# A change to a kernel

A Trainium2 kernel in raw Bass. Each change is traced through the code before it is run; then its result is given, and at the end why.

## The inputs

From the reference program:

~~~python
D_MODEL = 1024
BATCH = 1
SEQ = 256
DEPTH = 2
CHUNK = 64
N_MIXERS = 2
N_ATTN_LAYERS = (DEPTH + 1) // 2
N_REC_LAYERS = DEPTH // 2
N_HEADS = 16
HEAD_DIM = D_MODEL // N_HEADS
LEFT_CHUNKS = 8
BAND_CHUNKS = LEFT_CHUNKS + 1
BAND = BAND_CHUNKS * CHUNK
MAX_REL_DIST = 128
N_REL = 2 * MAX_REL_DIST + 1
NEG_INF = -1e30
D_RNN = D_MODEL
N_RG_BLOCKS = 8
RG_BLOCK = D_RNN // N_RG_BLOCKS
CONV_WIDTH = 4
RG_C = 8.0
D_FF = 4 * D_MODEL
RMS_EPS = 1e-6
DEPTH_2 = 1
HEAD_DIM_2 = 64
ATTN_WIDTH = D_MODEL // 2
N_ATTN_HEADS = ATTN_WIDTH // HEAD_DIM_2
N_KV_HEADS = 2
KV_WIDTH = N_KV_HEADS * HEAD_DIM_2
WINDOW = 128
BLOCK = 128
ROPE_THETA = 500000.0
ROTARY_DIM = HEAD_DIM_2 // 4
POOL_WINDOWS = (2, 4, 8, 16)
N_POOL_GROUPS = len(POOL_WINDOWS)
POOL_WIDTH = D_MODEL // 2
POOL_GROUP_WIDTH = POOL_WIDTH // N_POOL_GROUPS
MIX_WIDTH = ATTN_WIDTH + POOL_WIDTH
IN_WIDTH = ATTN_WIDTH + 2 * KV_WIDTH + POOL_WIDTH
D_FF_2 = 2816
EPS = 1e-6
_drawn_inputs = setup_inputs
def setup_inputs(seed=0):
    out = dict(first_inputs(seed))
    for name, value in second_inputs(seed + 1).items():
        if name != "x":
            out[name + "_2"] = value
    return out
def setup_inputs(seed=0):
    import zlib
    import numpy as np
    out = dict(_drawn_inputs(seed))
    spreads = {}
    factors = {'rec_b_ga': 28.226,
     'rec_b_gx': 8.0,
     'rec_b_o': 4.418,
     'sink_logits_2': 30.501,
     'ffn2_norm_2': 3.067}
    for name, (base, spread) in spreads.items():
        noise = np.random.default_rng([zlib.crc32(name.encode()), seed]).standard_normal(out[name].shape)
        drawn = base * np.exp(spread * noise) if base else spread * noise
        out[name] = jnp.asarray(drawn.astype(out[name].dtype))
    for name, factor in factors.items():
        out[name] = (out[name] * factor).astype(out[name].dtype)
    return out
~~~

## The kernel

This version passes the check below. Parts that the changes do not touch are left out, as marked.

~~~python
from dataclasses import dataclass, field
import numpy as np
import concourse.bass as bass
from concourse import mybir
F32 = mybir.dt.float32
F32R = mybir.dt.float32r
BF16 = mybir.dt.bfloat16
ACT = mybir.ActivationFunctionType
ALU = mybir.AluOpType
P = 128
S = 256
T = S // P
D = 1024
KB = D // P
# ... lines 15 to 28 left out
RING = 3
RAW = 6
LOOK = RING - 1
HALF = D // 2
VECTORS = [("norm_mix0", 8), ("norm_mlp0", 8), ("norm_mix1", 8), ("norm_mlp1", 8), ("norm_final", 8),
# ... lines 34 to 39 stand in the diff
    n0: int
    nu: int
    pairs: int
    g0: int
    @property
    def each(self):
        return self.nu + 1
# ... lines 47 to 52 stand in the diff
        return self.n0 + self.each * (p + 2) - 2 if p < self.pairs - 1 else self.n0 + self.each * self.pairs - 1
N_V, N_QK, N_WO = 0, 4, 12
FM0 = Ffn(M0, 16, 1, 16, 0)
N_REC, N_RO = 48, 56
FM1 = Ffn(M1, 60, 1, 16, 16)
FF1 = Ffn(F1, 92, 2, 11, 32)
N_MIX, N_OUT = 125, 130
FF2 = Ffn(F2, 134, 2, 11, 43)
TOTAL = 167
G_NU2 = 32
def bcast(ap, *dims):
    return bass.AP(tensor=ap.tensor, offset=ap.offset, ap=[list(ap.ap[0])] + [list(d) for d in dims])
def pair(ap):
    return ap.rearrange("p (b s) -> p b s", b=2)
def r32(ap):
    return ap.bitcast(F32)
def build(nc, A, out):
    def sb(name, shape, dt=F32):
        return nc.alloc_sbuf_tensor(name, shape, dt)[tuple(slice(None) for _ in shape)]
    raw = [sb(f"raw{i}", [P, PIECE]) for i in range(RAW)]
# ... lines 73 to 79 stand in the diff
    zeros = sb("zeros", [P, P], BF16)
# ... lines 81 to 86 stand in the diff
    cols = sb("cols", [P, ncols])
    extra = sb("extra", [P, 4 * KB])
    gate_w = sb("gate_w", [P, 2, KB, P])
    pool_w = sb("pool_w", [P, PG, P])
    tiny = sb("tiny", [P, 6, 4])
    sink = sb("sink", [P, HEADS_2])
    vbuf = sb("v", [P, T, D])
    work_bytes = 47 * 1024
    work = nc.alloc_sbuf_tensor("work", [P, work_bytes // 4], F32)
    bank = [nc.alloc_psum_tensor(f"bank{i}", [P, 512], F32)[:, :] for i in range(8)]
    acc = [[bank[0], bank[1]], [bank[2], bank[3]]]
    def at(kib, *shape):
        n, o = int(np.prod(shape)), int(kib * 256)
        assert (o + n) * 4 <= work_bytes, (kib, shape)
        v = work[:, o:o + n]
        if len(shape) == 1:
            return v
        names = "abcd"[:len(shape)]
        return v.rearrange(f"p ({' '.join(names)}) -> p {' '.join(names)}", **dict(zip(names, shape)))
# ... lines 106 to 112 left out
    sem = nc.alloc_semaphore
    landed = [sem(f"landed{i}") for i in range(RAW)]
    hi_done, lo_done, used = sem("hi_done"), sem("lo_done"), sem("used")
    x_in = [sem(f"x_in{t}") for t in range(T)]
    vec_in = [sem(f"vec_in{g}") for g in range(2)]
    in_rel, in_bias, in_gate_a, in_gate_x, in_pool_w, in_sink, in_b_o, in_norm_final, in_norm_last, \
        in_rope, in_mats, in_mask2, in_pool_m = (sem(f"in_{n}") for n in (
            "rel", "bias", "gate_a", "gate_x", "pool_w", "sink", "b_o", "norm_final", "norm_last", "rope", "mats",
            "mask2", "pool_m"))
    er_out, out_done = sem("er_out"), sem("out_done")
    consts = sem("consts")
    vec_turned, cols_done = sem("vec_turned"), sem("cols_done")
    acc_done, h_added, ss_done = sem("acc_done"), sem("h_added"), sem("ss_done")
    turned, xhi_done, xlo_done = sem("turned"), sem("xhi_done"), sem("xlo_done")
    ss_both, var_done, rstd_done, diag_done, spread_done, rms_done = (sem(n) for n in (
# ... lines 128 to 135 stand in the diff
    conv_pad, x_left, y_left, conv_first, conv_tap, gates_done, r_done, ig_done, nt_done, bx_done = (sem(n) for n in (
        "conv_pad", "x_left", "y_left", "conv_first", "conv_tap", "gates_done", "r_done", "ig_done", "nt_done",
        "bx_done"))
    a_done, sq_done, m_done, mult_done, b_dve, b_pool, hs_done, y_done, o_done, xT_read, h_bo = (sem(n) for n in (
        "a_done", "sq_done", "m_done", "mult_done", "b_dve", "b_pool", "hs_done", "y_done", "o_done", "xT_read",
        "h_bo"))
    mix_left, pc_closed, pc_left, pool_d, d_left, k_rot, v_turned, v2_done = (sem(n) for n in (
        "mix_left", "pc_closed", "pc_left", "pool_d", "d_left", "k_rot", "v_turned", "v2_done"))
    kc_done, k2_done, qcos_done, q_rot, qsin_done, q2_done, pool_y = (sem(n) for n in (
        "kc_done", "k2_done", "qcos_done", "q_rot", "qsin_done", "q2_done", "pool_y"))
    last_h, last_ss, last_sum, last_var, last_root, last_r, last_hn, last_left, last_right = (sem(n) for n in (
# ... lines 147 to 171 left out
    assert len(pieces) == TOTAL
    vec_rows = at(0, 2, P)
    VEC_ROWS = [P, ncols - P]
# ... lines 175 to 187 stand in the diff
    er_dram = nc.dram_tensor("er_scratch", [N_HEADS, ER], F32, kind="Internal").ap()
    BP = S + CONV - 1
    xb, xc, rr, nt = at(4, KB, BP), at(13, KB, S), at(21, KB, S), at(29, KB, S)
    ig, sq = [at(37 + i, S) for i in range(2)], [at(39 + i, S) for i in range(2)]
    bo = at(41, D)
    nf = at(8, D)
    q2, k2, v2 = at(24, 4, S), at(28, 4, S), vbuf[:, :, 0:P]
    cs_t, mats, mask2 = at(18, 2, S), at(20, 5, P), at(32, T, S)
    pcT, dT, pool_m = at(4, T, 4 * P), at(8, PG, S), at(36, T, PG, S)
    kv = at(12, 2 * S)
# ... lines 198 to 203 left out
    class Heads:
        def __init__(self, name, pairs, widths, q, k, v, masks, pt, pp, sinks):
# ... lines 206 to 210 left out
            self.qkhi, self.qklo, self.s, self.tm, self.nm, self.ex, self.tr, self.pt0, self.pt1, self.pv, self.rc, \
                self.oo = (sem(f"{name}_{k}") for k in ("qkhi", "qklo", "s", "tm", "nm", "ex", "tr", "pt0", "pt1",
                                                       "pv", "rc", "o"))
            if sinks:
                self.sd, self.es, self.sa = (sem(f"{name}_{k}") for k in ("sd", "es", "sa"))
# ... lines 216 to 220 left out
        def cut(self, t):
# ... lines 222 to 228 left out
    def rms_pair():
        return bcast(rms, [0, 2], [1, S])
# ... lines 231 to 234 left out
    def sync(e):
        for t in range(T):
            e.dma_start(h[:, t, :], A["x"][t * P:(t + 1) * P, :]).then_inc(x_in[t], 16)
        for n, src in enumerate(pieces):
            if n >= RAW:
                e.wait_ge(lo_done, n - RAW + 1)
            dst = raw[n % RAW].rearrange("p (k c) -> p k c", k=src.shape[1])
            e.dma_start(dst, src).then_inc(landed[n % RAW], 16)
        for t in range(T):
            for half, ready in enumerate((last_left, last_right)):
                here = slice(half * HALF, (half + 1) * HALF)
                e.wait_ge(ready, t + 1)
                e.dma_start(out[t * P:(t + 1) * P, here], res[:, t, here]).then_inc(out_done, 16)
# ... lines 248 to 250 left out
    def scalar(e):
        def hi(n):
            e.wait_ge(landed[n % RAW], 16 * (n // RAW + 1))
            if n >= RING:
                e.wait_ge(used, n - RING + 1)
            e.activation(w_hi[n % RING], raw[n % RAW], ACT.Copy).then_inc(hi_done, 1)
# ... lines 257 to 260 left out
        def square(j, half, t):
            if j:
                e.wait_ge(h_added, 4 * (j - 1) + 2 * half + t + 1)
            else:
                e.wait_ge(x_in[t], 16)
            i = 2 * half + t
            e.activation(junk[:, i, :], h[:, t, half * HALF:(half + 1) * HALF], ACT.Square,
                         accum_out=ssq[:, i:i + 1]).then_inc(ss_done, 1)
        def turn(j, later):
# ... lines 270 to 272 left out
                x_hi(j, k)
            hi(later)
            for t in range(T):
# ... lines 276 to 293 stand in the diff
                e.activation(at(4 * t, D), h[:, t, :], ACT.Square, accum_out=ssq2[:, t:t + 1]).then_inc(hn_ss, 1)
        def feed_forward(f):
            hi(f.n0 + LOOK)
            if f.nu == 2:
                hi(f.n0 + 1 + LOOK)
                if f.j == F1:
# ... lines 300 to 313 left out
        def split_qk(a, j):
            for x, xh in ((a.q, qk_home(j)[0][0]), (a.k, qk_home(j)[0][1])):
                if j >= 2:
                    e.wait_ge(a.s, 2 * j - 2)
                e.activation(xh, x[:, j, :], ACT.Copy).then_inc(a.qkhi, 1)
# ... lines 319 to 329 left out
        def copy_turned(a, j):
# ... lines 331 to 334 left out
            e.activation(a.pt[1][:, 0:n], bank[7][:, 0:n], ACT.Copy).then_inc(a.pt1, 1)
        def heads_to_xT(slot, dst, k):
            e.wait_ge(oT_turned, k + 1)
            e.activation(xT_hi[:, 2 * slot:2 * slot + 2, :], pair(dst), ACT.Copy).then_inc(mix_hi, 1)
# ... lines 339 to 346 left out
        for k in range(4, KB):
            x_hi(L0, k)
        hi(1)
        for half in range(2):
            for t in range(T):
                square(L0, half, t)
        e.wait_ge(sp_step, 2)
        e.activation(sp[2], sp[1], ACT.Exp).then_inc(sp_exp, 1)
        for n in (2, 3, 4):
# ... lines 356 to 362 stand in the diff
                e.activation(vbuf[:, t, half * 512:(half + 1) * 512], acc[t][half], ACT.Copy,
                             scale=rstd[:, t:t + 1]).then_inc(v_done, 1)
        hi(5)
# ... lines 366 to 394 left out
        def gates(n):
            dst = bank[n % 4]
# ... lines 397 to 438 left out
        def pc_leave(t):
            if t == 0:
                e.wait_ge(pc_closed, 1)
            else:
                e.wait_ge(used, N_MIX + 4)
            e.activation(pcT[:, t, :], pc_bank[t], ACT.Copy, scale=rstd[:, t:t + 1]).then_inc(pc_left, 1)
        def d_leave(p):
            e.wait_ge(pool_d, p + 1)
            e.activation(dT[:, 2 * p:2 * p + 2, :], pair(d_bank[p]), ACT.Copy).then_inc(d_left, 1)
        def pool_split(p, homes):
            e.wait_ge(pool_y, 2 * p + 2)
            if p:
                e.wait_ge(used, N_MIX + 5)
            for i in range(2):
                e.activation(homes[i], y_bank[p][:, i * S:(i + 1) * S], ACT.Copy,
# ... lines 454 to 457 left out
        for t in range(T):
            e.activation(v2[:, t, :], bank[7][:, t * P:(t + 1) * P], ACT.Copy).then_inc(v2_done, 1)
        hi(N_MIX + 4)
        e.wait_ge(q2_done, 1)
        split_qk(a2, 0)
# ... lines 463 to 469 stand in the diff
        exps(a2, 1)
        hi(N_OUT + 1)
        d_leave(0)
        d_leave(1)
        pool_split(0, [z_hi[:, 2, i * S:(i + 1) * S] for i in range(2)])
        pool_split(1, [xT_hi[:, 2 + i, :] for i in range(2)])
# ... lines 476 to 490 left out
        for t in range(T):
            for half in range(2):
                i = 2 * t + half
                e.wait_ge(last_h, i + 1)
# ... lines 495 to 497 left out
            e.activation(root[:, t:t + 1], var[:, t:t + 1], ACT.Sqrt).then_inc(last_root, 1)
            e.wait_ge(last_r, t + 1)
            e.wait_ge(last_hn, t + 1)
            e.activation(res[:, t, 0:HALF], hn[:, t, 0:HALF], ACT.Copy,
                         scale=rstd[:, t:t + 1]).then_inc(last_left, 1)
    def vector(e):
        def lo(n):
            e.wait_ge(hi_done, n + 1)
            e.tensor_tensor(w_lo[n % RING], raw[n % RAW], r32(w_hi[n % RING]), ALU.subtract).then_inc(lo_done, 1)
        def add(j, n_next, half, t):
            here = slice(half * HALF, (half + 1) * HALF)
            if (half, t) == (1, 1):
# ... lines 510 to 516 stand in the diff
            e.scalar_tensor_tensor(out=xT_lo[:, k, :], in0=turn_banks[j][k % 4][:, 0:S], scalar=gains[j][:, k:k + 1],
                                   in1=r32(xT_hi[:, k, :]), op0=ALU.mult, op1=ALU.subtract).then_inc(xlo_done, 1)
        def variance(j):
            e.wait_ge(ss_done, 4 * j + 4)
            e.tensor_tensor(var, ssq[:, 0:2], ssq[:, 2:4], ALU.add).then_inc(ss_both, 1)
            e.wait_ge(ss_both, j + 1)
            e.tensor_scalar(var, var, 1.0 / D, EPS, ALU.mult, ALU.add).then_inc(var_done, 1)
        def diags(j):
# ... lines 525 to 534 stand in the diff
                x_lo(j, k)
            for t in range(T):
                add(j, n_next, 1, t)
            for k in range(4, KB):
# ... lines 539 to 573 stand in the diff
            e.wait_ge(zhi_done, g_ + 1)
            e.wait_ge(z_f, g_ + 1)
            e.tensor_tensor(z_lo[:, s, :], z, r32(z_hi[:, s, :]), ALU.subtract).then_inc(zlo_done, 1)
# ... lines 577 to 583 stand in the diff
        def normed_variance():
            e.wait_ge(hn_ss, 2)
            e.tensor_scalar(var, ssq2, 1.0 / D, EPS, ALU.mult, ALU.add).then_inc(hn_var, 1)
        def both_rstds():
            e.wait_ge(hn_rstd, 1)
            e.wait_ge(hn_done, 2)
            e.tensor_tensor(rstd, rstd, rstd2, ALU.mult).then_inc(rstd_both, 1)
        def feed_forward(f):
            if f.j == F1:
                normed_h()
            lo(f.n0 + LOOK)
            if f.j == F1:
                normed_variance()
            if f.nu == 2:
                lo(f.n0 + 1 + LOOK)
# ... lines 599 to 606 stand in the diff
                n = f.ups(p)
                if n + LOOK < TOTAL:
                    lo(n + LOOK)
                if f.nu == 2:
# ... lines 611 to 614 left out
                if n + f.nu + LOOK < TOTAL:
                    lo(n + f.nu + LOOK)
# ... lines 617 to 621 left out
        def mask_and_max(a, j, hd):
# ... lines 623 to 625 left out
            for t in range(T):
                c = 2 * hd + t
                e.tensor_tensor_reduce(a.pp[hd][:, a.cut(t)], bank[4 + hd][:, a.cut(t)], a.masks(j, hd, t), 1.0, NEG,
                                       ALU.add, ALU.max, mx[:, c:c + 1]).then_inc(a.tm, 1)
# ... lines 630 to 664 left out
        def heads_to_xT(slot, dst, k):
            here = slice(2 * slot, 2 * slot + 2)
# ... lines 667 to 700 left out
        def qk_leave(m):
            to = (kT if m % 2 else qT)[:, m // 2 * 2:m // 2 * 2 + 2, :]
            e.wait_ge(used, N_QK + m + 1)
            e.scalar_tensor_tensor(out=to, in0=pair(bank[1 + m % 3]), scalar=1.0 if m % 2 else QSCALE,
                                   in1=rms_pair(), op0=ALU.mult, op1=ALU.mult).then_inc(qk_left, 1)
# ... lines 706 to 730 left out
        e.tensor_copy(er[0:N_HEADS, FAR:ER], bcast(table[0:N_HEADS, FAR:FAR + 1], [0, ER - FAR])).then_inc(er_far, 1)
        lo(5)
        spread(L0)
# ... lines 734 to 740 stand in the diff
        qk_leave(1)
        e.wait_ge(v_done, 4)
        e.wait_ge(bias_done, 1)
# ... lines 744 to 780 left out
        def conv(p):
            for n in (2 * p, 2 * p + 1):
                e.wait_ge(conv_first, n + 1)
                for tap in range(1, CONV):
                    if tap > 1:
                        e.wait_ge(conv_tap, 3 * n + tap - 1)
                    e.scalar_tensor_tensor(out=xc[:, n, :], in0=xb[:, n, tap:tap + S],
                                           scalar=col("conv_w", tap * KB + n), in1=xc[:, n, :], op0=ALU.mult,
                                           op1=ALU.add).then_inc(conv_tap, 1)
        def y_pair(p):
            e.wait_ge(used, N_REC + 4 + p + 1)
            e.tensor_tensor(xb[:, 2 * p:2 * p + 2, 0:S], pair(bank[[5, 6, 7, 4][p]]), rms_pair(),
                            ALU.mult).then_inc(y_left, 1)
        def scan(n):
# ... lines 795 to 801 left out
            e.tensor_tensor_scan(nt[:, n, :], rr[:, n, :], xc[:, n, :], 0.0, ALU.mult, ALU.add).then_inc(hs_done, 1)
        def mixed(p):
# ... lines 804 to 807 left out
            for n in (2 * p, 2 * p + 1):
                e.wait_ge(mix_hi, 4 + n + 1)
                e.tensor_tensor(xT_lo[:, n, :], xc[:, n, :], r32(xT_hi[:, n, :]),
                                ALU.subtract).then_inc(mix_lo, 1)
        e.wait_ge(ss_done, 4 * L1 + 4)
        e.tensor_scalar(xb[:, :, 0:CONV - 1], bcast(vec("b_in")[:, 0:1], [1, KB], [0, CONV - 1]), -1.0, None,
# ... lines 814 to 820 stand in the diff
            conv(p)
            x_pair(p + 1)
        lo(N_REC + 6)
# ... lines 824 to 826 left out
        for n in range(KB):
            e.wait_ge(sq_done, n + 1)
            e.scalar_tensor_tensor(out=nt[:, n, :], in0=sq[n % 2], scalar=1.0, in1=nt[:, n, :], op0=ALU.add,
# ... lines 830 to 851 left out
        def mix_leave(m, dst, scale=1.0):
# ... lines 853 to 855 left out
        def rope_q(i):
            e.wait_ge(mix_left, 2 + i)
            e.tensor_tensor(q2[:, 2 * i:2 * i + 2, :], pair(qf), two(cos), ALU.mult).then_inc(qcos_done, 1)
            e.wait_ge(q_rot, i + 1)
            e.wait_ge(k2_done, i + 1)
            e.tensor_tensor(pair(tq), pair(rot_bank[i]), two(sin), ALU.mult).then_inc(qsin_done, 1)
            e.wait_ge(qcos_done, i + 1)
            e.wait_ge(qsin_done, i + 1)
            e.tensor_tensor(q2[:, 2 * i:2 * i + 2, :], q2[:, 2 * i:2 * i + 2, :], pair(tq),
                            ALU.add).then_inc(q2_done, 1)
        def rope_k(g):
# ... lines 867 to 872 left out
            e.tensor_tensor(k2[:, 2 * g:2 * g + 2, :], two(tq[:, 0:S]), two(tq[:, S:2 * S]),
                            ALU.add).then_inc(k2_done, 1)
# ... lines 875 to 879 left out
                                       op1=ALU.subtract).then_inc(mix_lo, 1)
        def masks(j):
            for hd in range(2):
# ... lines 883 to 889 stand in the diff
        e.wait_ge(in_rope, 16)
        rope_k(0)
        mix_leave(1, pair(qf), QSCALE)
# ... lines 893 to 926 left out
        store_o(a2, 3)
        heads_to_xT(3, bank[4], 17)
        lo(FF2.n0)
# ... lines 930 to 935 stand in the diff
                    e.wait_ge(used, TOTAL)
# ... lines 937 to 944 stand in the diff
            e.wait_ge(last_ss, 2 * t + 2)
            if t:
                e.wait_ge(last_r, t)
            v = var[:, t:t + 1]
            e.tensor_tensor(v, ssq[:, 2 * t:2 * t + 1], ssq[:, 2 * t + 1:2 * t + 2], ALU.add).then_inc(last_sum, 1)
            e.wait_ge(last_sum, t + 1)
            e.tensor_scalar(v, v, 1.0 / D, EPS, ALU.mult, ALU.add).then_inc(last_var, 1)
            e.wait_ge(last_root, t + 1)
            e.reciprocal(rstd[:, t:t + 1], root[:, t:t + 1]).then_inc(last_r, 1)
            e.wait_ge(last_r, t + 1)
            e.wait_ge(last_hn, t + 1)
            e.tensor_scalar(res[:, t, HALF:], hn[:, t, HALF:], rstd[:, t:t + 1], None, ALU.mult).then_inc(last_right, 1)
    def gpsimd(e):
        def rstds(j):
            e.wait_ge(var_done, j + 1)
            e.tensor_tensor(rstd, var, minus_half, ALU.pow).then_inc(rstd_done, 1)
# ... lines 961 to 964 left out
        e.memset(ones, 1.0).then_inc(consts, 1)
# ... lines 966 to 977 left out
        e.memset(bias[0:CHUNK, :, 0:CHUNK], NEG).then_inc(bias_done, 1)
        e.dma_start(gate_w[:, 0], A["w_ga"].rearrange("n c e -> c n e")).then_inc(in_gate_a, 16)
# ... lines 980 to 986 stand in the diff
            e.wait_ge(x_left, p + 1)
            for n in (2 * p, 2 * p + 1):
                e.tensor_scalar(xc[:, n, :], xb[:, n, 0:S], col("conv_w", n), conv_bias[:, n:n + 1], ALU.mult,
                                ALU.add).then_inc(conv_first, 1)
# ... lines 991 to 1010 left out
        e.wait_ge(in_b_o, 16)
        e.wait_ge(turned, KB * L1 + KB)
# ... lines 1013 to 1019 stand in the diff
        e.tensor_tensor(rstd2, var, minus_half, ALU.pow).then_inc(hn_rstd, 1)
        e.dma_start(cs_t, A["rope"]).then_inc(in_rope, 16)
# ... lines 1022 to 1024 left out
        rstds(X2)
        rstds(F2)
        e.dma_start(nf, row_bcast(A["norm_last"], D)).then_inc(in_norm_last, 16)
    def tensor(e):
# ... lines 1029 to 1031 left out
        def u_block(n, k, dst):
            whi = w_hi[n % RING].rearrange("p (k c) -> p k c", k=KB)
            wlo = w_lo[n % RING].rearrange("p (k c) -> p k c", k=KB)
            for b in range(2):
                o, cut = dst[:, b * S:(b + 1) * S], slice(b * P, (b + 1) * P)
                e.matmul(o, whi[:, k, cut], xT_hi[:, k, :], start=(k == 0 and b == 0), stop=False,
                         skip_group_check=True)
                e.matmul(o, whi[:, k, cut], xT_lo[:, k, :], start=False, stop=False, skip_group_check=True)
# ... lines 1040 to 1049 stand in the diff
                    between[k]()
        def d_part(n, lhs, t, kks, halves, first=False, last=False):
            whi = w_hi[n % RING].rearrange("p (k c) -> p k c", k=2)
            wlo = w_lo[n % RING].rearrange("p (k c) -> p k c", k=2)
            for kk in kks:
                xhi, xlo = lhs(kk, t)
                for x, ws in ((xhi, (whi, wlo)), (xlo, (whi,))):
                    for w in ws:
                        for half in halves:
                            mm = e.matmul(acc[t][half], x, w[:, kk, half * 512:(half + 1) * 512],
# ... lines 1060 to 1062 left out
        def d_piece(n, lhs, first=False):
            split(n)
            d_part(n, lhs, 0, (0, 1), (0, 1), first)
            d_part(n, lhs, 1, (0, 1), (0, 1), first).then_inc(used, 1)
# ... lines 1067 to 1081 left out
        def closing(two, j, rest=None):
            n2, lhs2 = two
            split(n2)
            for t in range(T):
                d_part(n2, lhs2, t, (0, 1), (0,), last=True).then_inc(acc_done, 1)
# ... lines 1087 to 1090 left out
            d_part(n2, lhs2, 0, (0, 1), (1,), last=True).then_inc(acc_done, 1)
# ... lines 1092 to 1094 left out
            d_part(n2, lhs2, 1, (0, 1), (1,), last=True).then_inc(used, 1)
        def closing_tokens(one, two, closed):
            (n1, lhs1), (n2, lhs2) = one, two
# ... lines 1098 to 1138 stand in the diff
            one, two = ((f.down(x), from_z(x % f.bufs)) for x in (p - 1, p))
            z_ready(p - 1)
            split(one[0])
            if j_next is None:
                d_part(*one, 0, (0, 1), (0, 1))
                z_ready(p)
                split(two[0])
                d_part(*two, 0, (0, 1), (0, 1), last=True).then_inc(last_closed, 1)
                closing_tokens(one, two, last_closed)
            else:
# ... lines 1149 to 1151 left out
                closing(two, j_next, lambda: d_part(*one, 1, (0, 1), (1,)).then_inc(used, 1))
        def scores(a, j):
            (q_hi, k_hi), (q_lo, k_lo) = qk_home(j)
            e.wait_ge(a.qklo, 2 * j + 2)
            for hd in range(2):
# ... lines 1157 to 1159 left out
                for t in range(T):
                    dst, w, tok = bank[4 + hd][:, a.cut(t)], a.widths[t], slice(t * P, (t + 1) * P)
                    e.matmul(dst, q_hi[r, tok], k_hi[r, 0:w], start=True, stop=False)
                    e.matmul(dst, q_hi[r, tok], k_lo[r, 0:w], start=False, stop=False)
                    mm = e.matmul(dst, q_lo[r, tok], k_hi[r, 0:w], start=False, stop=True)
                mm.then_inc(a.s, 1)
# ... lines 1166 to 1175 left out
        def apply_weights(a, j):
# ... lines 1177 to 1180 left out
            for hd in range(2):
                for t in range(T):
                    mine = [(i, kt) for i, (tt, kt) in enumerate(a.tiles) if tt == t]
                    for m, (i, kt) in enumerate(mine):
                        cols_ = a.values(j, hd)[0]
                        o = (2 * hd + t) * P
                        mm = e.matmul(bank[6][:, o:o + cols_.stop - cols_.start], a.pt[hd][:, i * P:(i + 1) * P],
# ... lines 1188 to 1203 left out
        for i in range(2):
            e.wait_ge(xlo_done, KB * L0 + 2 * i + 2)
            d_piece(N_V + i, from_xT(i), first=(i == 0))
        one, two = (N_V + 2, from_xT(2)), (N_V + 3, from_xT(3))
        e.wait_ge(xlo_done, KB * L0 + KB)
# ... lines 1209 to 1211 left out
        d_part(*two, 0, (0, 1), (0, 1), last=True).then_inc(v_closed, 1)
        closing_tokens(one, two, v_closed)
        spread(L0)
        def qk_piece(m, steps=()):
            n, dst = N_QK + m, bank[1 + m % 3]
# ... lines 1217 to 1220 left out
            for k in range(KB):
                mm = u_block(n, k, dst)
                if k == KB - 1:
                    mm.then_inc(used, 1)
                if steps and k in (1, 3, 4, 6):
                    steps[(1, 3, 4, 6).index(k)]()
        def nothing():
            pass
# ... lines 1229 to 1235 stand in the diff
                         lambda: turn_weights(a1, m - 3, 1), lambda: apply_weights(a1, m - 3)))
        def out_beside(a, j, n, lhs, first=False):
            turn_weights(a, j - 1, 0)
# ... lines 1239 to 1242 left out
            d_part(n, lhs, 1, (0, 1), (0, 1), first).then_inc(used, 1)
# ... lines 1244 to 1255 left out
        d_part(N_WO, from_xT(0), 1, (0, 1), (0, 1), True).then_inc(used, 1)
# ... lines 1257 to 1276 left out
        closing(two, M0, lambda: d_part(*one, 1, (0, 1), (1,)).then_inc(used, 1))
        feed_forward(FM0, L1)
        def gates(n):
            dst = bank[n % 4]
# ... lines 1281 to 1284 left out
            e.matmul(dst[:, S:2 * S], gate_w[:, 1, n, :], xc[:, n, :], start=True, stop=True).then_inc(gates_done, 1)
# ... lines 1286 to 1289 left out
        for m in range(2, 6):
            n, dst = N_REC + m, bank[[6, 4, 5, 6][m - 2]]
# ... lines 1292 to 1294 left out
            for k in range(KB):
                mm = u_block(n, k, dst)
                if k == KB - 1:
                    mm.then_inc(used, 1)
                if k == 3:
# ... lines 1300 to 1306 stand in the diff
        for k in range(KB):
            u_block(N_REC + 7, k, bank[4]).then_inc(xT_read if k < KB - 1 else used, 1)
        for i in range(2):
# ... lines 1310 to 1314 left out
        for t, half in ((0, 0), (1, 0), (0, 1)):
            d_part(*one, t, (0, 1), (half,))
        e.wait_ge(mix_lo, 4 + 8)
        closing(two, M1, lambda: d_part(*one, 1, (0, 1), (1,)).then_inc(used, 1))
        feed_forward(FM1, F1)
        feed_forward(FF1, X2)
        def pc_part(i, t, kks):
            n = N_MIX + 2 + i
            whi = w_hi[n % RING].rearrange("p (k c) -> p k c", k=4)
            wlo = w_lo[n % RING].rearrange("p (k c) -> p k c", k=4)
            tok = slice(t * P, (t + 1) * P)
            for kk in kks:
                k = 4 * i + kk
                e.matmul(pc_bank[t], xT_hi[:, k, tok], whi[:, kk, :], start=(k == 0), stop=False, skip_group_check=True)
                e.matmul(pc_bank[t], xT_hi[:, k, tok], wlo[:, kk, :], start=False, stop=False, skip_group_check=True)
                mm = e.matmul(pc_bank[t], xT_lo[:, k, tok], whi[:, kk, :], start=False, stop=(k == KB - 1),
                              skip_group_check=True)
            return mm
        def turn_kv():
            e.wait_ge(mix_left, 1)
            e.wait_ge(in_mats, 16)
            for g in range(KV_2):
# ... lines 1337 to 1343 stand in the diff
        def rot_q(i):
            e.wait_ge(mix_left, 2 + i)
            if i:
                e.wait_ge(a2.tm, 8)
            e.matmul(rot_bank[i], mats[:, 0, :], qf, start=True, stop=True).then_inc(q_rot, 1)
        def pool_means(p):
            e.wait_ge(in_pool_m, 16)
            e.wait_ge(pc_left, 2)
            for i in range(2):
# ... lines 1353 to 1355 left out
                mm = e.matmul(d_bank[p][:, i * S + BAND0:(i + 1) * S], pcT[:, 1, g * P:(g + 1) * P],
                              pool_m[:, 1, g, BAND0:], start=False, stop=True, skip_group_check=True)
            mm.then_inc(pool_d, 1)
# ... lines 1359 to 1370 left out
        pc_part(0, 1, range(4)).then_inc(used, 1)
# ... lines 1372 to 1501 left out
~~~

## The check

Each version is built for the chip and then run in the instruction-level simulator with its race detector on. The run must end, and the outputs must be finite and agree with the reference within bounds. A version can fail by a data race, a semaphore race, a deadlock, NaN or inf, wrong values, a read of memory that it has not written, or a refusal by the build. The simulator fills memory that was never written with NaN and refuses most reads of bytes that still belong to an earlier tile.

## Change 1, to the kernel above

~~~diff
--- before.py
+++ after.py
@@ -34,6 +34,8 @@
            ("ffn1_norm", 8), ("mix_norm", 8), ("ffn2_norm", 8), ("b_in", 16), ("conv_b", 8), ("b_ga", 8),
            ("b_gx", 8), ("a_param", 8), ("conv_w", 8 * CONV), ("pool_scale", PG)]
 L0, M0, L1, M1, F1, X2, F2 = range(7)
+SPREAD = {j: i + 1 for i, j in enumerate((L0, L1, F1, X2, F2))}
+SCALED = {L1: 1, F1: 2, X2: 3}
 @dataclass
 class Ffn:
     j: int
@@ -47,6 +49,11 @@
     @property
     def bufs(self):
         return 3 if self.nu == 1 else 2
+    def sums(self, p, i):
+        return (self.g0 if self.nu == 1 else 2 * self.g0 - G_NU2) + self.nu * p + i + 1
+    def banks(self, p, i):
+        b = 4 + 2 * (p % 2 if self.nu == 1 else i)
+        return b, b + 1
     def ups(self, p):
         return self.n0 if p == 0 else self.n0 + self.each * p - 1
     def down(self, p):
@@ -73,7 +80,8 @@
     w_hi = [sb(f"w_hi{i}", [P, PIECE], F32R) for i in range(RING)]
     w_lo = [sb(f"w_lo{i}", [P, PIECE], F32R) for i in range(RING)]
     h = sb("h", [P, T, D])
-    xT_hi, xT_lo = sb("xT_hi", [P, KB, S], F32R), sb("xT_lo", [P, KB, S], F32R)
+    xT = sb("xT", [P, KB, 2, S], F32R)
+    xT_hi, xT_lo = xT[:, :, 0, :], xT[:, :, 1, :]
     z_hi, z_lo = sb("z_hi", [P, 3, 2 * S], F32R), sb("z_lo", [P, 3, 2 * S], F32R)
     rms = sb("rms", [P, S])
     ident, ones = sb("ident", [P, P]), sb("ones", [P, S])
@@ -81,6 +89,7 @@
     diag = sb("diag", [P, T, P])
     rstd, rstd2, var = sb("rstd", [P, T]), sb("rstd2", [P, T]), sb("var", [P, T])
     root = sb("root", [P, T])
+    down_scale = sb("down_scale", [P, T])
     minus_half = sb("minus_half", [P, T])
     ssq, ssq2 = sb("ssq", [P, 2 * T]), sb("ssq2", [P, T])
     ncols = sum(n for _, n in VECTORS)
@@ -128,8 +137,9 @@
         "ss_both", "var_done", "rstd_done", "diag_done", "spread_done", "rms_done"))
     hn_done, hn_ss, hn_var, hn_rstd, rstd_both = (sem(n) for n in ("hn_done", "hn_ss", "hn_var", "hn_rstd", "rstd_both"))
     v_closed, last_closed = sem("v_closed"), sem("last_closed")
-    z_t, z_f, zhi_done, zlo_done = sem("z_t"), sem("z_f"), sem("zhi_done"), sem("zlo_done")
-    z_g, z_s = sem("z_g"), sem("z_s")
+    z_f, zhi_done, zlo_done = sem("z_f"), sem("zhi_done"), sem("zlo_done")
+    z_g, z_s, z_low, z_sum = sem("z_g"), sem("z_s"), sem("z_low"), sem("z_sum")
+    scale_done = sem("scale_done")
     sp_step, sp_exp, er_near, er_far, bias_done, v_done, qk_left = (sem(n) for n in (
         "sp_step", "sp_exp", "er_near", "er_far", "bias_done", "v_done", "qk_left"))
     oT_turned, mix_hi, mix_lo = sem("oT_turned"), sem("mix_hi"), sem("mix_lo")
@@ -175,13 +185,13 @@
     junk = at(0, 2 * T, HALF)
     turn_banks = [[bank[i] for i in {L0: (5, 6, 7, 4), X2: (6, 7, 4, 5)}.get(j, (6, 7, 0, 2))] for j in range(7)]
     MIX_BANK = {0: 0, 1: 2, 4: 0}
+    spread_bank = {L0: bank[7], L1: bank[7], F1: bank[1], X2: bank[7], F2: bank[1]}
     a_ = vec("a_param")
     spp, spn, gg = extra[:, 0:KB], extra[:, KB:2 * KB], extra[:, 2 * KB:3 * KB]
     conv_bias = extra[:, 3 * KB:]
     gains = [vec("norm_mix0"), vec("norm_mlp0"), vec("norm_mix1"), vec("norm_mlp1"), gg, vec("mix_norm"),
              vec("ffn2_norm")]
-    acc_scale = [None, 1.0, 1.0, 1.0, 1.0, 0.5, 1.0]
-    tmp = [at(0, 2 * S), at(2, 2 * S), at(4, 2 * S)]
+    tmp, low = [at(0, 2 * S), at(2, 2 * S), at(4, 2 * S)], at(12, 2 * S)
     table, er = at(4, FAR + 1), at(5.5, ER)
     sp = [at(7 + i / 16, KB) for i in range(6)]
     qT, kT, bias = at(24, KB, S), at(32, KB, S), at(8, N_HEADS, S)
@@ -276,18 +286,23 @@
                 square(j, 1, t)
             for k in range(4, KB):
                 x_hi(j, k)
+        def low_leaves(f, p, i):
+            e.wait_ge(used, f.ups(p) + i + 1)
+            if f.sums(p, i) > 1:
+                e.wait_ge(z_sum, 2 * f.sums(p, i) - 2)
+            for b, n in enumerate(f.banks(p, i)):
+                e.activation(low[:, b * S:(b + 1) * S], bank[n][:, S:2 * S], ACT.Copy).then_inc(z_low, 1)
         def gate(f, p):
+            low_leaves(f, p, 0)
             e.wait_ge(z_g, f.g0 + p - G_NU2 + 1)
             e.activation(tmp[0], tmp[0], ACT.Silu).then_inc(z_s, 1)
         def z_finish(f, p):
             g, s = f.g0 + p, p % f.bufs
-            e.wait_ge(z_t if f.nu == 1 else z_f, g + 1)
+            low_leaves(f, p, f.nu - 1)
+            e.wait_ge(z_f, g + 1)
             if p >= f.bufs:
                 e.wait_ge(used, f.down(p - f.bufs) + 1)
-            if f.nu == 1:
-                e.activation(z_hi[:, s, :], tmp[0], ACT.Square).then_inc(zhi_done, 1)
-            else:
-                e.activation(z_hi[:, s, :], tmp[2], ACT.Copy).then_inc(zhi_done, 1)
+            e.activation(z_hi[:, s, :], tmp[f.nu], ACT.Copy).then_inc(zhi_done, 1)
         def normed_squares():
             for t in range(T):
                 e.wait_ge(hn_done, t + 1)
@@ -356,7 +371,7 @@
             hi(n)
         for t in range(T):
             e.wait_ge(v_closed, t + 1)
-            e.wait_ge(rstd_done, L0 + 1)
+            e.wait_ge(rstd_done, SPREAD[L0])
             for half in range(2):
                 if t and half:
                     e.wait_ge(used, N_V + 4)
@@ -463,7 +478,7 @@
         split_qk(a2, 1)
         hi(N_OUT)
         exps(a2, 0)
-        e.wait_ge(rstd_done, X2 + 1)
+        e.wait_ge(rstd_done, SPREAD[X2])
         pc_leave(0)
         pc_leave(1)
         copy_turned(a2, 0)
@@ -510,7 +525,8 @@
                 e.wait_ge(used, n_next)
             else:
                 e.wait_ge(acc_done, 3 * (j - 1) + 2 * half + t + 1)
-            e.scalar_tensor_tensor(out=h[:, t, here], in0=acc[t][half], scalar=acc_scale[j], in1=h[:, t, here],
+            by = down_scale[:, t:t + 1] if j in SCALED else 1.0
+            e.scalar_tensor_tensor(out=h[:, t, here], in0=acc[t][half], scalar=by, in1=h[:, t, here],
                                    op0=ALU.mult, op1=ALU.add).then_inc(h_added, 1)
         def x_lo(j, k):
             e.wait_ge(xhi_done, KB * j + k + 1)
@@ -525,10 +541,12 @@
             if j == F1:
                 e.wait_ge(rstd_both, 1)
             else:
-                e.wait_ge(rstd_done, j + 1)
+                e.wait_ge(rstd_done, SPREAD[j])
             for t in range(T):
                 e.tensor_scalar(diag[:, t, :], ident, rstd[:, t:t + 1], None, ALU.mult).then_inc(diag_done, 1)
         def turn(j, n_next):
+            if j in SCALED:
+                e.wait_ge(scale_done, SCALED[j])
             for t in range(T):
                 add(j, n_next, 0, t)
             for k in range(4):
@@ -539,35 +557,35 @@
                 x_lo(j, k)
             variance(j)
             lo(n_next + 1)
-            if j != F1:
+            if j in SPREAD and j != F1:
                 diags(j)
         def spread(j):
-            e.wait_ge(spread_done, j + 1)
-            e.tensor_copy(rms, bank[7][:, 0:S]).then_inc(rms_done, 1)
+            e.wait_ge(spread_done, SPREAD[j])
+            e.tensor_copy(rms, spread_bank[j][:, 0:S]).then_inc(rms_done, 1)
+        def sums(f, p, i, t):
+            e.wait_ge(used, f.ups(p) + i + 1)
+            for b, n in enumerate(f.banks(p, i)):
+                e.wait_ge(z_low, 2 * f.sums(p, i) - 1 + b)
+                here = slice(b * S, (b + 1) * S)
+                e.tensor_tensor(t[:, here], bank[n][:, 0:S], low[:, here], ALU.add).then_inc(z_sum, 1)
+            e.wait_ge(z_sum, 2 * f.sums(p, i))
         def gate(f, p):
-            e.wait_ge(used, f.ups(p) + 1)
+            sums(f, p, 0, tmp[0])
             if p == 0:
-                e.wait_ge(rms_done, f.j + 1)
-            e.tensor_tensor(pair(tmp[0]), pair(bank[4 + p % f.bufs * 2]), rms_pair(), ALU.mult).then_inc(z_g, 1)
+                e.wait_ge(rms_done, SPREAD[f.j])
+            e.tensor_tensor(pair(tmp[0]), pair(tmp[0]), rms_pair(), ALU.mult).then_inc(z_g, 1)
         def z_finish(f, p):
             g_, s = f.g0 + p, p % f.bufs
-            src = bank[4 + s * f.nu + f.nu - 1]
-            e.wait_ge(used, f.ups(p) + f.nu)
             if f.nu == 1:
                 t, z = tmp[0], tmp[1]
-                if p == 0:
-                    e.wait_ge(rms_done, f.j + 1)
-                else:
+                sums(f, p, 0, t)
+                if p:
                     e.wait_ge(zhi_done, g_)
-                e.scalar_tensor_tensor(out=pair(t), in0=pair(src), scalar=0.0, in1=rms_pair(), op0=ALU.max,
-                                       op1=ALU.mult).then_inc(z_t, 1)
-                e.wait_ge(z_t, g_ + 1)
-                e.tensor_tensor(z, t, t, ALU.mult).then_inc(z_f, 1)
+                e.scalar_tensor_tensor(out=z, in0=t, scalar=0.0, in1=t, op0=ALU.max, op1=ALU.mult).then_inc(z_f, 1)
             else:
                 g, u, z = tmp
-                e.tensor_tensor(pair(u), pair(src), rms_pair(), ALU.mult).then_inc(z_t, 1)
+                sums(f, p, 1, u)
                 e.wait_ge(z_s, g_ - G_NU2 + 1)
-                e.wait_ge(z_t, g_ + 1)
                 if p:
                     e.wait_ge(zhi_done, g_)
                 e.tensor_tensor(z, g, u, ALU.mult).then_inc(z_f, 1)
@@ -577,7 +595,7 @@
         def normed_h():
             e.wait_ge(in_norm_final, 16)
             e.wait_ge(turned, KB * F1 + KB)
-            e.wait_ge(rstd_done, F1 + 1)
+            e.wait_ge(rstd_done, SPREAD[F1])
             for t in range(T):
                 e.scalar_tensor_tensor(out=h[:, t, :], in0=h[:, t, :], scalar=rstd[:, t:t + 1], in1=nf, op0=ALU.mult,
                                        op1=ALU.mult).then_inc(hn_done, 1)
@@ -599,8 +617,12 @@
             if f.j == F1:
                 both_rstds()
                 diags(F1)
-            spread(f.j)
-            if f.nu == 2:
+            if f.nu == 1:
+                e.wait_ge(var_done, f.j + 1)
+                e.reciprocal(down_scale, var).then_inc(scale_done, 1)
+            else:
+                spread(f.j)
+                e.tensor_scalar(down_scale, rstd, 0.5, None, ALU.mult).then_inc(scale_done, 1)
                 gate(f, 0)
             z_finish(f, 0)
             for p in range(1, f.pairs):
@@ -734,7 +756,7 @@
         lo(6)
         e.wait_ge(sp_exp, 1)
         small_steps(4)
-        e.wait_ge(rms_done, L0 + 1)
+        e.wait_ge(rms_done, SPREAD[L0])
         qk_leave(0)
         lo(7)
         small_steps(4)
@@ -814,7 +836,7 @@
                         ALU.mult).then_inc(conv_pad, 1)
         lo(N_REC + 2)
         spread(L1)
-        e.wait_ge(rms_done, L1 + 1)
+        e.wait_ge(rms_done, SPREAD[L1])
         x_pair(0)
         for p in range(3):
             lo(N_REC + p + 3)
@@ -883,7 +905,7 @@
                 mask_and_max(a2, j, hd)
         lo(N_MIX + 2)
         spread(X2)
-        e.wait_ge(rms_done, X2 + 1)
+        e.wait_ge(rms_done, SPREAD[X2])
         e.wait_ge(ss_done, 4 * X2 + 4)
         mix_leave(0, pair(kv))
         lo(N_MIX + 3)
@@ -930,6 +952,7 @@
         turn(F2, FF2.n0)
         feed_forward(FF2)
         e.wait_ge(in_norm_last, 16)
+        e.wait_ge(scale_done, 4)
         for t in range(T):
             for half in range(2):
                 if (t, half) == (1, 1):
@@ -937,8 +960,8 @@
                 else:
                     e.wait_ge(last_closed, 2 * t + half if t else 1)
                 here = slice(half * HALF, (half + 1) * HALF)
-                e.scalar_tensor_tensor(out=h[:, t, here], in0=acc[t][half], scalar=0.5, in1=h[:, t, here],
-                                       op0=ALU.mult, op1=ALU.add).then_inc(last_h, 1)
+                e.scalar_tensor_tensor(out=h[:, t, here], in0=acc[t][half], scalar=down_scale[:, t:t + 1],
+                                       in1=h[:, t, here], op0=ALU.mult, op1=ALU.add).then_inc(last_h, 1)
                 e.wait_ge(last_h, 2 * t + half + 1)
                 hn_ = e.tensor_tensor(hn[:, t, here], h[:, t, here], nf[:, here], ALU.mult)
             hn_.then_inc(last_hn, 1)
@@ -980,7 +1003,6 @@
         e.dma_start(gate_w[:, 1], A["w_gx"].rearrange("n c e -> c n e")).then_inc(in_gate_x, 16)
         e.dma_start(pool_w, A["pool_w"].rearrange("n c e -> c n e")).then_inc(in_pool_w, 16)
         e.dma_start(sink, row_bcast(A["sink"], HEADS_2)).then_inc(in_sink, 16)
-        rstds(M0)
         rstds(L1)
         e.dma_start(bo, row_bcast(A["b_o"], D)).then_inc(in_b_o, 16)
         def conv(p):
@@ -1013,7 +1035,7 @@
         e.wait_ge(ss_done, 4 * L1 + 4)
         for t in range(T):
             e.tensor_tensor(h[:, t, :], h[:, t, :], bo, ALU.add).then_inc(h_bo, 1)
-        rstds(M1)
+        e.wait_ge(var_done, M1 + 1)
         e.dma_start(nf, row_bcast(A["norm_final"], D)).then_inc(in_norm_final, 16)
         rstds(F1)
         e.wait_ge(hn_var, 1)
@@ -1040,10 +1062,20 @@
                 last = e.matmul(o, wlo[:, k, cut], xT_hi[:, k, :], start=False, stop=(k == KB - 1),
                                 skip_group_check=True)
             return last
-        def u_piece(n, dst, between=None):
+        def u_wide(n, k, banks):
+            whi = w_hi[n % RING].rearrange("p (k c) -> p k c", k=KB)
+            wlo = w_lo[n % RING].rearrange("p (k c) -> p k c", k=KB)
+            for b, i in enumerate(banks):
+                cut = slice(b * P, (b + 1) * P)
+                e.matmul(bank[i], whi[:, k, cut], xT[:, k, :, :].rearrange("p b s -> p (b s)"), start=(k == 0),
+                         stop=False, skip_group_check=True)
+                last = e.matmul(bank[i][:, 0:S], wlo[:, k, cut], xT_hi[:, k, :], start=False, stop=(k == KB - 1),
+                                skip_group_check=True)
+            return last
+        def u_piece(n, dst, between=None, block=u_block):
             split(n)
             for k in range(KB):
-                mm = u_block(n, k, dst)
+                mm = block(n, k, dst)
                 if k == KB - 1:
                     mm.then_inc(used, 1)
                 if between and k in between:
@@ -1098,41 +1130,39 @@
             d_part(n1, lhs1, 1, (0, 1), (0, 1)).then_inc(used, 1)
             d_part(n2, lhs2, 1, (0, 1), (0,), last=True).then_inc(closed, 1)
             d_part(n2, lhs2, 1, (0, 1), (1,), last=True).then_inc(used, 1)
-        def first_u_piece(j, n, dst):
+        def first_u_piece(j, n, dst, block=u_block):
             split(n)
             for k in range(KB):
                 e.wait_ge(xlo_done, KB * j + k + 1)
-                mm = u_block(n, k, dst)
+                mm = block(n, k, dst)
                 if k == 1:
                     for i in range(4, KB):
                         turn(j, i)
             mm.then_inc(used, 1)
         def spread(j):
             for t in range(T):
-                e.wait_ge(diag_done, 2 * j + t + 1)
-                sp_ = e.matmul(bank[7][:, t * P:(t + 1) * P], ones[:, 0:P], diag[:, t, :], start=True, stop=True)
+                e.wait_ge(diag_done, 2 * SPREAD[j] - 1 + t)
+                sp_ = e.matmul(spread_bank[j][:, t * P:(t + 1) * P], ones[:, 0:P], diag[:, t, :], start=True, stop=True)
             sp_.then_inc(spread_done, 1)
         def feed_forward(f, j_next):
-            def ups(p, between=None):
+            def ups(p):
                 for i in range(f.nu):
-                    if p >= f.bufs:
-                        e.wait_ge(z_g if f.nu == 2 and i == 0 else z_t,
-                                  f.g0 + p - f.bufs + 1 - (G_NU2 if f.nu == 2 and i == 0 else 0))
-                    if p == 1 and i == 1:
-                        e.wait_ge(rms_done, f.j + 1)
-                    u_piece(f.ups(p) + i, bank[4 + p % f.bufs * f.nu + i], between if i == 0 else None)
+                    before = p - 2 if f.nu == 1 else p - 1
+                    if before >= 0:
+                        e.wait_ge(z_sum, 2 * f.sums(before, i))
+                    u_piece(f.ups(p) + i, f.banks(p, i), None, u_wide)
             def z_ready(p):
                 e.wait_ge(zhi_done, f.g0 + p + 1)
                 e.wait_ge(zlo_done, f.g0 + p + 1)
-            first_u_piece(f.j, f.n0, bank[4])
+            first_u_piece(f.j, f.n0, f.banks(0, 0), u_wide)
             for i in range(1, f.nu):
-                u_piece(f.n0 + i, bank[4 + i])
+                u_piece(f.n0 + i, f.banks(0, i), {7: lambda: spread(f.j)}, u_wide)
             for p in range(1, f.pairs - 1):
-                ups(p, {3: lambda: spread(f.j)} if p == 1 else None)
+                ups(p)
+                z_ready(p - 1)
                 if p == 1:
                     for i in range(4):
                         e.matmul(bank[i][:, 0:2], zeros, zeros[:, 0:2], start=True, stop=False, skip_group_check=True)
-                z_ready(p - 1)
                 d_piece(f.down(p - 1), from_z((p - 1) % f.bufs))
             p = f.pairs - 1
             ups(p)
@@ -1229,7 +1259,7 @@
         qk_piece(0)
         qk_piece(1)
         qk_piece(2, (nothing, lambda: scores(a1, 0), nothing, nothing))
-        e.wait_ge(rms_done, L0 + 1)
+        e.wait_ge(rms_done, SPREAD[L0])
         e.wait_ge(bias_done, 1)
         for m in range(3, 8):
             qk_piece(m, (lambda: turn_weights(a1, m - 3, 0), lambda: scores(a1, m - 2),
@@ -1300,7 +1330,7 @@
                     gates(2 * m - 4)
                 if k == 6:
                     gates(2 * m - 3)
-        e.wait_ge(rms_done, L1 + 1)
+        e.wait_ge(rms_done, SPREAD[L1])
         u_piece(N_REC + 6, bank[7])
         e.wait_ge(x_left, 4)
         split(N_REC + 7)
@@ -1337,7 +1367,7 @@
                 e.matmul(k_bank[g][:, 0:S], mats[:, 1 + 2 * g, :], kv[:, 0:S], start=True, stop=True)
                 e.matmul(k_bank[g][:, S:2 * S], mats[:, 2 + 2 * g, :], kv[:, 0:S], start=True,
                          stop=True).then_inc(k_rot, 1)
-            e.wait_ge(rms_done, X2 + 1)
+            e.wait_ge(rms_done, SPREAD[X2])
             for t in range(T):
                 e.transpose(bank[7][:, t * P:(t + 1) * P], kv[:, S + t * P:S + (t + 1) * P], ident).then_inc(
                     v_turned, 1)
~~~

### Trace

1. Hunks in order.
 - `SPREAD` (L0..F2 → 1..5) and `SCALED` (L1, F1, X2 → 1..3) are new; `Ffn.sums` and `Ffn.banks` are new.
 - `xT_hi`/`xT_lo` become views of one `xT [P,KB,2,S]`; `down_scale` (8 bytes per partition) is added.
 - Semaphores: `z_t` goes; `z_low`, `z_sum`, `scale_done` come.
 - `spread_bank` puts F1 and F2 in bank 1; `low` is at 12 KiB; `acc_scale` goes.
 - Scalar: `low_leaves`; `z_hi` now always a Copy of `tmp[f.nu]`.
 - Vector: `sums`, a new `gate`/`z_finish`, `down_scale`, `add` scaled by it.
 - GpSimd: `rstds(M0)` goes, `rstds(M1)` becomes a bare wait.
 - Tensor: `u_wide`, spread moved, zero matmuls after `z_ready`, new `ups` waits.

2. Arithmetic. FM0 and FM1 drop rms: relu(r·u)² = r²·relu(u)², and r² is 1/var per token. `e.reciprocal(down_scale, var)` runs after `variance` has made mean+EPS. Tokens are the partitions of `acc[t][half]`, so `down_scale[:, t:t + 1]` is the right column. FF keeps `tmp[0]`·rms before Silu and defers r of the up branch: 0.5·rstd replaces the old 0.5. For F1 the combined rstd is read after `both_rstds`. `max(t,0)*t` is relu². The algebra holds.

3. Counters. `scale_done` rises by FM0, FM1, FF1, FF2 to 1, 2, 3, 4; the waits are 1 (turn L1), 2 (turn F1), 3 (turn X2), 4 (end). Both writer and reader are on Vector with that wait between. `sums`: FM0 g0=0 gives 1..16, FM1 17..32, FF1 2·32−32=32 gives 33..54, FF2 86−32=54 gives 55..76. There are no gaps, and each adds two to `z_low` and `z_sum`.

4. Are the renumbered spread counters consistent? `rstds` for L1, F1, X2, F2 is printed, so L1 brings `rstd_done` to 2 if the unprinted L0 call supplies 1. `diags` runs for `j in SPREAD and j != F1` plus F1 itself, two increments each; PE waits `2 * SPREAD[j] - 1 + t`, i.e. 5 and 6 for F1. Some L0/L1/X2 spread calls lie in lines left out. The printed ones agree.

5. Does `u_wide` accumulate correctly? At k=0, `start=True` covers all 512 columns of the bank, setting every bit; the `wlo` matmul adds into 0:S. Later k add. Columns 0:S hold whi·xhi+wlo·xhi, S:2S whi·xlo; their sum is the old three products. The second half never gets `stop=True`; the Trainium skill says `last_mm` has no observable effect and that a synchronised partial read is allowed. Moving size is 512, one bank, contiguous in `xT`. `first_u_piece` waits `xlo_done` at KB·j+k+1 before each k, so xT_lo is written.

6. Do Scalar and Vector collide in one bank? Scalar reads bank 4's upper half (`z_low` 1), then bank 5's (2). Vector waits `z_low >= 2s-1+b`: for s=1, bank 4 after 1, bank 5 after 2. So Vector on bank 4 overlaps only Scalar on bank 5. `tensor_tensor` has one PSUM input, as `low` is in SBUF.

7. When may PE refill? nu=1: p=2 returns to (4,5) and waits `z_sum` ≥ 2·sums(0,0)=2; p=15 on (6,7) waits for p=13. nu=2: p=1,i=0 waits for sum (0,0). Vector's sum follows Scalar's read, so the one wait covers both.
 At p=1, nu=1, banks 6,7 are written with no wait; they served as turn banks for k=4,5. `first_u_piece` has waited for the eighth `xlo_done`, which follows those reads. The same covers piece n0+1 for nu=2.
 At block end, turns into 6,7 come in `closing` after `z_ready` of the last pair, hence after its sums.

8. Bank 1 for the spread: could it overwrite accumulators still being read? Bank 1 is acc[0][1]. Vector's `add(j, n_next, 1, t)` precedes `x_lo` for k=4..7, and PE passed all of those before spreading at k=7 of piece n0+1. The zero matmuls now follow `z_ready(0)`, which needs `gate(f, 0)`, which needs the rms copy out of bank 1. Closed by moving that line below `z_ready`.

9. `low`, 12–14 KiB. Scalar's rewrite waits `z_sum` 2s−2, both halves read. Overlaps: `bias` (8–24), `kv` (12–14), `xc` (from 13), and `xb`, ending at 4096+8·259·4=12384, 96 bytes inside. All belong to mixer phases: before FM0, `used >= 17` follows the attention; xb is written by Vector after its own last read of `low`; FM1's first write needs `used` 61, after `mix_lo`. `nf` stops at 12. No overlap in time.

10. `tmp`. nu=1: Scalar now reads `tmp[1]`; Vector rewrites it after `zhi_done >= g_`. `tmp[0]` is touched by Vector only, with `z_sum` waited before the read. nu=2: the next sum into `tmp[0]` follows the mult that waited `z_s`. `tmp[2]` has `zhi_done`. Squares into 0–8 KiB finish before `variance` or `normed_variance`.

11. Removed `rstds`. Waits lost: var_done M0+1, but `rstds(L1)` waits for L1+1, later. M1's wait is kept before the `nf` DMA, protecting xb's bytes. var is read by Vector's reciprocal and next overwritten by Vector.

12. Deadlock, nu=2 start: Vector's diags need normed squares, then PE spreads after piece n0+1 has incremented `used`. Vector needs no later PE step before the spread: `lo(n0+3)` needs `used` n0+1. PE's ups(1) needs sums (0,0),(0,1); their weights n0+2, n0+3 are already split. Then piece n0+4 needs `used` n0+2, already passed. For p=2, n0+5 and n0+6 need n0+3 and n0+4. Scalar's loop is partly left out, but `low_leaves` waits only for `used` values which its old `z_g`/`z_f` waits already implied, plus earlier sums. No cycle appears.

13. Space grows by 8 bytes in SBUF and two semaphores. All new operands are fp32 or F32R at aligned addresses; sliced `xT` views keep dim 0 as partitions.

14. Weighing: no printed fault was found. The riskiest access is the spread into accumulator bank 1; `z_ready(p - 1)` ahead of the zero matmuls and the `xlo_done` waits close it. The remaining risk sits in unprinted lines and the unstopped half bank. The version is expected to pass.

Verdict before the run: it passes the check (chance of passing: 83 in 100).

### Result

The version passed the check. It also gave the right result on a Trainium2 chip.

## Why change 1 passed

A near version failed with a data race:

~~~text
RaceCondition: Single-core race (core 0)
WRITE(work) without proper synchronization with prior op WRITE(work) which is DVE instruction #373, but this WRITE is only synchronized with DVE instructions through #372. The current op is SDMA packets on SWDGE queue 0 (qPoolDynamic) engines 0,1,2,3,4,5,6,7,8,9,10,11,12,13,14,15 (#8 on engine 0).
Prior Instruction I-2674 : DVE TensorTensor wait:S[used]>=54 out=[dt.float32@work_set+1542:[[12032, 128], [259, 2], [1, 256]]] in=[dt.float32@bank6_set:[[512, 128], [1, 512]], dt.float32@rms_set:[[256, 128], [0, 2], [1, 256]]] op=AluOpType.mult  update:S[y_left]++1
[cut]
~~~

From that version to this one:

~~~diff
--- before.py
+++ after.py
@@ -192,5 +192,5 @@
     gains = [vec("norm_mix0"), vec("norm_mlp0"), vec("norm_mix1"), vec("norm_mlp1"), gg, vec("mix_norm"),
              vec("ffn2_norm")]
-    tmp, low = [at(0, 2 * S), at(2, 2 * S), at(4, 2 * S)], at(6, 2 * S)
+    tmp, low = [at(0, 2 * S), at(2, 2 * S), at(4, 2 * S)], at(12, 2 * S)
     table, er = at(4, FAR + 1), at(5.5, ER)
     sp = [at(7 + i / 16, KB) for i in range(6)]
@@ -1036,4 +1036,5 @@
         for t in range(T):
             e.tensor_tensor(h[:, t, :], h[:, t, :], bo, ALU.add).then_inc(h_bo, 1)
+        e.wait_ge(var_done, M1 + 1)
         e.dma_start(nf, row_bcast(A["norm_final"], D)).then_inc(in_norm_final, 16)
         rstds(F1)
~~~

The easy place to break was GpSimd's wait. Dropping `rstds(M1)` also drops its `var_done` wait, and the next GpSimd line is the DMA into `nf`, `at(8, D)`, floats 2048 to 3071 of `work`.

The near version had no wait there. Its message names a DVE write at `work_set+1542`, `[259, 2], [1, 256]`, from `bank6_set` after `used`>=54. That is `y_pair(1)`: xb starts at float 1024, 1024+2·259=1542, and N_REC+4+1+1=54. It ends at float 1542+259+255=2056, so it shares floats 2048 to 2056 with `nf`. The other side is an SDMA write on the Pool queue, ordered only through DVE #372. It is likely the norm_final load; the message does not name that line.

Here `e.wait_ge(var_done, M1 + 1)` stands before the DMA. Vector increments `var_done` in `variance`, at M1 after all of `y_pair`, so #373 is covered. The rule is the message's: a DMA must be synchronised with the earlier writer of its bytes.

The other difference, `low` from `at(6, 2 * S)` to `at(12, 2 * S)`, is not the cause: 6 to 8 KiB does not meet `nf` at 8 to 12 KiB.

The trace in hindsight. The forecast was right. Step 11 decided it: "M1's wait is kept before the `nf` DMA, protecting xb's bytes", which is exactly what the near version's message shows missing.

Step 4 is false in part: "Some L0/L1/X2 spread calls lie in lines left out". Both L0 calls are printed, on Vector after `lo(5)` and on PE after `closing_tokens(one, two, v_closed)`; only the PE calls for L1 and X2 are unprinted.

Step 4 also rested on an unprinted L0 `rstds`, step 7 on `closing`, which is partly left out, and step 12 on Scalar's loop. The pass settles those doubts for the simulator, the half bank without `stop=True` included; the separate chip run gave the right result.

To carry over. When a compute step is removed from a queue that also issues DMAs, list the waits that go with it, and check in bytes whether a later DMA on that queue relied on them to stay behind another engine's accesses to a shared work area.
